# A change to a kernel

A Trainium2 kernel in Tile. Each change is traced through the code before it is run; then its result is given, and at the end why.

## The inputs

From the reference program:

~~~python
D_MODEL = 1024
BATCH = 1
SEQ = 256
DEPTH = 2
D_MIX = D_MODEL
ATT_HEADS = 8
ATT_HEAD_DIM = 64
ATT_WIDTH = ATT_HEADS * ATT_HEAD_DIM
MLSTM_HEADS = 4
MLSTM_HEAD_DIM = 128
MLSTM_WIDTH = MLSTM_HEADS * MLSTM_HEAD_DIM
Q_RANK = 256
N_IDX_HEADS = 8
IDX_DIM = 64
INDEX_TOPK = 256
Q_BLOCK = 128
MLSTM_CHUNK = 64
CONV_WIDTH = 4
FFN_HIDDEN = -(-8 * D_MODEL // (3 * 256)) * 256
ROPE_THETA = 10000.0
EPS = 1e-6
IN_SPLITS = (Q_RANK, ATT_WIDTH, ATT_WIDTH, IDX_DIM, N_IDX_HEADS,
             MLSTM_WIDTH, MLSTM_WIDTH, MLSTM_WIDTH, MLSTM_WIDTH, MLSTM_HEADS, MLSTM_HEADS)
IN_COLS = sum(IN_SPLITS)
kernel_name = "hybrid_dsa_mlstm_sandwich_adaln_block"
_drawn_inputs = setup_inputs
def setup_inputs(seed: int = 0) -> dict:
    key = jax.random.key(seed)
    ks = jax.random.split(key, 24)
    L = DEPTH
    def nrm(k, shape, scale):
        return jax.random.normal(k, shape, jnp.float32) * scale
    def gain(k, shape):
        return 1.0 + 0.05 * jax.random.normal(k, shape, jnp.float32)
    x = nrm(ks[0], (BATCH, SEQ, D_MODEL), 1.0)
    c = nrm(ks[1], (BATCH, D_MODEL), 1.0)
    offsets = jax.random.randint(ks[2], (BATCH, 1), 0, 1024, dtype=jnp.int32)
    positions = (offsets + jnp.arange(SEQ, dtype=jnp.int32)[None, :]).astype(jnp.int32)
    b_fgate = (jnp.linspace(3.0, 6.0, MLSTM_HEADS, dtype=jnp.float32)[None, :]
               + nrm(ks[14], (L, MLSTM_HEADS), 0.1))
    return {
        "x": x,
        "c": c,
        "positions": positions,
        "w_mod": nrm(ks[3], (L, D_MODEL, 6 * D_MODEL), 0.5 * D_MODEL ** -0.5),
        "b_mod": nrm(ks[4], (L, 6 * D_MODEL), 0.01),
        "mix_norm_pre": gain(ks[5], (L, D_MODEL)),
        "mix_norm_post": gain(ks[6], (L, D_MODEL)),
        "w_in": nrm(ks[7], (L, D_MODEL, IN_COLS), D_MODEL ** -0.5),
        "q_latent_norm": gain(ks[8], (L, Q_RANK)),
        "w_q_up": nrm(ks[9], (L, Q_RANK, ATT_WIDTH), Q_RANK ** -0.5),
        "w_qidx_up": nrm(ks[10], (L, Q_RANK, N_IDX_HEADS * IDX_DIM), Q_RANK ** -0.5),
        "conv_w": nrm(ks[11], (L, CONV_WIDTH, 2 * MLSTM_WIDTH), CONV_WIDTH ** -0.5),
        "conv_b": nrm(ks[12], (L, 2 * MLSTM_WIDTH), 0.01),
        "b_igate": nrm(ks[13], (L, MLSTM_HEADS), 0.1),
        "b_fgate": b_fgate,
        "attn_out_norm": gain(ks[15], (L, ATT_WIDTH)),
        "mlstm_out_norm": gain(ks[16], (L, MLSTM_WIDTH)),
        "w_out": nrm(ks[17], (L, D_MIX, D_MODEL), D_MIX ** -0.5),
        "ffn_norm_pre": gain(ks[18], (L, D_MODEL)),
        "ffn_norm_post": gain(ks[19], (L, D_MODEL)),
        "w_gate_up": nrm(ks[20], (L, D_MODEL, 2 * FFN_HIDDEN), D_MODEL ** -0.5),
        "w_down": nrm(ks[21], (L, FFN_HIDDEN, D_MODEL), FFN_HIDDEN ** -0.5),
    }
def setup_inputs(seed=0):
    import zlib
    import numpy as np
    out = dict(_drawn_inputs(seed))
    spreads = {}
    factors = {'conv_b': 24.535,
     'b_igate': 64.0,
     'mlstm_out_norm': 10.975,
     'q_latent_norm': 3.847,
     'attn_out_norm': 5.737,
     'ffn_norm_post': 2.756}
    for name, (base, spread) in spreads.items():
        noise = np.random.default_rng([zlib.crc32(name.encode()), seed]).standard_normal(out[name].shape)
        drawn = base * np.exp(spread * noise) if base else spread * noise
        out[name] = __import__('jax').numpy.asarray(drawn.astype(out[name].dtype))
    for name, factor in factors.items():
        out[name] = (out[name] * factor).astype(out[name].dtype)
    return out
~~~

## The kernel

This version passes the check below. Parts that the changes do not touch are left out, as marked.

~~~python
import math
from contextlib import ExitStack
import numpy as np
import concourse.bass as bass
import concourse.tile as tile
from concourse import mybir
from concourse.masks import make_identity
from concourse._compat import with_exitstack
F32 = mybir.dt.float32
F32R = mybir.dt.float32r
BF16 = mybir.dt.bfloat16
I32 = mybir.dt.int32
AF = mybir.ActivationFunctionType
ALU = mybir.AluOpType
AX = mybir.AxisListType
P = 128
S = 256
NT = S // P
D = 1024
KD = D // P
L = 2
AH, AD = 8, 64
MH, MD = 4, 128
RANK = 256
FFN = 2816
# ... lines 26 to 28 left out
C_CQ, C_KA, C_VA, C_KI = 0, 256, 768, 1280
C_QM, C_KM, C_VM, C_OM, C_IF = 1352, 1864, 2376, 2888, 3400
MASKED = -3.3e38
# ... lines 32 to 39 left out
HEADS = ((0, 2, 4, 6, 1, 3, 5, 7), (0, 2, 1, 3, 4, 6, 5, 7))
SH_M, SC_M, G_M, SH_F, SC_F, G_F = range(6)
ROW_OF = {SC_M: ("Ar", "mix_pre", 1.0), SC_F: ("Ar", "ffn_pre", 1.0), G_M: ("gB", "mix_post", 0.0),
          G_F: ("gB", "ffn_post", 0.0)}
def r3(ap, a):
    return ap.rearrange("p (a b) -> p a b", a=a)
@with_exitstack
def tile_hybrid_decoder(ctx: ExitStack, tc: tile.TileContext, a, out):
    nc = tc.nc
    const = ctx.enter_context(tc.tile_pool(name="const", bufs=1))
    ring = ctx.enter_context(tc.tile_pool(name="ring", bufs=6))
    split = ctx.enter_context(tc.tile_pool(name="split", bufs=5))
    keep = ctx.enter_context(tc.tile_pool(name="keep", bufs=1))
    work = ctx.enter_context(tc.tile_pool(name="work", bufs=2))
    small = ctx.enter_context(tc.tile_pool(name="small", bufs=2))
    psA = ctx.enter_context(tc.tile_pool(name="psA", bufs=4, space=bass.MemoryType.PSUM))
    psB = ctx.enter_context(tc.tile_pool(name="psB", bufs=4, space=bass.MemoryType.PSUM))
    def bankA(name):
        return psA.tile([P, 512], F32, tag="A", name=name)
    def bankB(name):
        return psB.tile([P, 512], F32, tag="B", name=name)
    def t2k(name, dt=F32, n=512):
        return work.tile([P, n], dt, tag="t2k", name=name, bufs=8)
    def load(src, view, name):
        raw = ring.tile([P, 2048], F32, tag="raw", name=name)
# ... lines 65 to 74 stand in the diff
        return hv, lv
    def load_cols(w, c0, name):
        return load(w[:, c0:c0 + 256].rearrange("(k p) n -> p k n", p=P), lambda t: r3(t, 8), name)
    def load_rows(w, r, name):
        return load(w[r * 256:(r + 1) * 256, :].rearrange("(k p) n -> p k n", p=P), lambda t: r3(t, 2), name)
    def mm3(ps, lt, rt, first, last):
        nc.tensor.matmul(ps, lt[0], rt[0], start=first, stop=False)
        nc.tensor.matmul(ps, lt[0], rt[1], start=False, stop=False)
        nc.tensor.matmul(ps, lt[1], rt[0], start=False, stop=last)
# ... lines 84 to 86 left out
    ident = const.tile([P, P], F32, tag="ident", name="ident")
# ... lines 88 to 90 left out
    ones = const.tile([P, 1], F32, tag="ones", name="ones")
    nc.gpsimd.memset(ones, 1.0)
    one4 = ones[:MH, 0:1].to_broadcast([MH, S])
    nc.scalar.activation(crow, crow, AF.Silu)
    pc = bankB("pc")
# ... lines 96 to 124 stand in the diff
        w = load(a["w_mod"][l][c * 256:(c + 1) * 256, b * D:(b + 1) * D].rearrange("(k p) n -> p k n", p=P),
                 lambda t: r3(t, 2), f"wm{l}{b}{c}")
        for kk in range(2):
            k = 2 * c + kk
            if aside:
                o = acc if k == 0 else w[:, kk, :]
                nc.scalar.activation(o, w[:, kk, :], AF.Copy, scale=ccol[:, k:k + 1])
                for n in range(0, D if k else 0, 512):
                    nc.gpsimd.tensor_tensor(acc[:, n:n + 512], acc[:, n:n + 512], o[:, n:n + 512], op=ALU.add)
            elif k == 0:
                nc.vector.tensor_scalar_mul(acc, w[:, kk, :], ccol[:, k:k + 1])
            else:
                nc.vector.scalar_tensor_tensor(acc, w[:, kk, :], ccol[:, k:k + 1], acc, op0=ALU.mult, op1=ALU.add)
        if c == 3:
# ... lines 139 to 150 stand in the diff
        t = small.tile([P, 8], F32, tag=f"A{b}", name=f"A{l}{b}")
        nc.vector.scalar_tensor_tensor(t, mod_of(l, b), add, vec[l][norm], op0=ALU.add, op1=ALU.mult)
        return t
    def as_row(col, tag, nm):
        g = keep.tile([P, D], F32, tag=tag, name=nm)
# ... lines 156 to 167 left out
    def row_rms(halves, nm, between=()):
# ... lines 169 to 176 left out
    def xhalf(i, n):
        return x[:, i, n * 512:(n + 1) * 512]
# ... lines 179 to 186 left out
        return tuple(keep.tile([P, KD, S], F32R, tag=t, name=nm + t) for t in ("hh", "hl"))
    def first_norm(nm):
        xT = [work.tile([P, 4, S], F32, tag="big", name=f"{nm}xT{g}", bufs=3) for g in range(2)]
        for i in range(NT):
            r = row_rms([xhalf(i, 0), xhalf(i, 1)], f"{nm}x{i}")
            for g in range(2):
                xr = t2k(f"{nm}xr{i}{g}")
                nc.vector.tensor_scalar_mul(xr, xhalf(i, g), r)
                ps = bankB(f"{nm}pt{i}{g}")
                for j in range(4):
# ... lines 197 to 229 stand in the diff
        nc.scalar.copy(xs, src)
        pr = bankB(nm + "p")
        nc.tensor.matmul(pr, perm, xs, start=True, stop=True)
        cb = cosT[:, None, :].to_broadcast([P, 2, S])
        sb = sinT[:, None, :].to_broadcast([P, 2, S])
        nc.gpsimd.tensor_tensor(dst, r3(xs, 2), cb, op=ALU.mult)
        b = t2k(nm + "b")
        nc.vector.tensor_mul(r3(b, 2), r3(pr, 2), sb)
# ... lines 238 to 270 stand in the diff
        nc.sync.dma_start(rv[:, :, 72:80], win[:, C_IF:C_IF + 8].rearrange("(k p) n -> p k n", p=P))
        hi, lo = split_half(rv, nm + "wsm")
        ps = bankB(nm + "pki")
        for k in range(KD):
            mm3(ps[:80, :S], (hi[:, k, :], lo[:, k, :]), (h[0][:, k, :], h[1][:, k, :]), k == 0, k == KD - 1)
# ... lines 276 to 283 stand in the diff
        kidx = keep.tile([P, 1, S], F32, tag="kidx", name=nm + "kidx")
        rb = t2k(nm + "kib")
        nc.vector.tensor_mul(kidx[:, 0, :], pr[:, 0:S], cosT)
        nc.vector.tensor_mul(rb[:, :S], pr[:, S:], sinT)
        nc.vector.tensor_add(kidx[:, 0, :], kidx[:, 0, :], rb[:, :S])
        wif = small.tile([P, NT, 16], F32, tag="wif", name=nm + "wif")
        pw = bankB(nm + "pwif")
# ... lines 291 to 305 stand in the diff
        nc.sync.dma_start(rv[:, 1], a["w_q_up"][l].rearrange("(k p) n -> p k n", p=P))
        qT = {}
        for which, name in ((0, "qidx"), (1, "q")):
            qT[name] = keep.tile([P, 4, S], F32, tag=name, name=nm + name)
            uh, ul = split_half(rv[:, which], f"{nm}wup{which}")
# ... lines 311 to 317 left out
            if which == 0:
# ... lines 319 to 323 left out
                rq = small.tile([P, NT], F32, tag="rqm", name=nm + "rqm")
                nc.vector.tensor_scalar(rq, pq[:, 0:NT], EPS, None, op0=ALU.add)
                rq = rsqrt(rq, nm + "rq")
                rs = small.tile([P, NT], F32, tag="rs", name=nm + "rs")
                nc.vector.tensor_scalar(rs, rq, AD ** -0.5, None, op0=ALU.mult)
                wi = small.tile([P, NT, 8], F32, tag="wi", name=nm + "wi")
# ... lines 330 to 335 stand in the diff
            per = 512 // w_
            sc = work.tile([P, S], F32, tag="score", name=f"{nm}sc{i}")
            for h0 in range(0, 8, per):
                ps = bankA(f"{nm}pi{i}{h0}")
                for g in range(per):
                    hd = HEADS[i][h0 + g]
                    b = 64 * (hd % 2)
                    nc.tensor.matmul(ps[:, g * w_:(g + 1) * w_], qT["qidx"][b:b + 64, hd // 2, i * P:(i + 1) * P],
                                     kidx[b:b + 64, 0, :w_], start=True, stop=True)
                rl = t2k(f"{nm}rl{i}{h0}")
                nc.scalar.activation(rl, ps, AF.Relu)
                for g in range(per):
                    hd = HEADS[i][h0 + g]
# ... lines 349 to 353 left out
            nc.gpsimd.affine_select(out=sc[:, i * P:w_], in_=sc[:, i * P:w_], pattern=[[-1, P]], compare_op=ALU.is_ge,
                                    fill=MASKED, base=0, channel_multiplier=1)
            for t in range(NSEL // 8):
                m8 = small.tile([P, 8], F32, tag="m8", name=f"{nm}m8{i}{t}")
                nc.vector.max(out=m8, in_=sc[:, :w_])
                nc.vector.match_replace(out=sc[:, :w_], in_to_replace=m8, in_values=sc[:, :w_], imm_value=TAKEN)
            mk = keep.tile([P, w_], F32, tag=f"mask{i}", name=f"{nm}mk{i}")
            nc.vector.tensor_scalar(mk, sc[:, :w_], 0.5 * (MASKED + TAKEN), OFF, op0=ALU.is_gt, op1=ALU.mult)
# ... lines 362 to 405 stand in the diff
            for j in range(4):
                nc.tensor.transpose(ps[:, j * P:(j + 1) * P], src[:, j * P:(j + 1) * P], ident)
            tk = slice(i * P, (i + 1) * P)
            for j in range(4):
                nc.scalar.activation(cath[:, j0 + j, tk], ps[:, j * P:(j + 1) * P], AF.Identity, scale=gain[:, j:j + 1])
# ... lines 411 to 413 left out
        for i in range(NT):
# ... lines 415 to 418 left out
            for h0 in range(0, 8, 2 * per):
                lm = work.tile([P, 2 * per, w_], F32, tag="big", name=f"{nm}lm{i}{h0}", bufs=3)
                for g0 in range(0, 2 * per, per):
                    ps = bankA(f"{nm}pl{i}{h0}{g0}")
                    for g in range(per):
                        hd = HEADS[i][h0 + g0 + g]
# ... lines 425 to 431 left out
                for g in range(2 * per):
                    hd = HEADS[i][h0 + g]
                    nc.scalar.activation(lm[:, g, :], lm[:, g, :], AF.Exp, bias=mx[:, g:g + 1], accum_out=den[:, hd:hd + 1])
                for g0 in range(0, 2 * per, per):
                    pt = bankA(f"{nm}pT{i}{h0}{g0}")
# ... lines 437 to 442 left out
                    for g in range(per):
                        hd = HEADS[i][h0 + g0 + g]
# ... lines 445 to 454 left out
            nc.vector.tensor_mul(sa, sa, rd)
            nc.vector.tensor_mul(sa, sa, rd)
            nc.vector.tensor_scalar(sa, sa, EPS, None, op0=ALU.add)
            ra = rsqrt(sa, f"{nm}ra{i}")
            nc.vector.tensor_mul(rd, rd, ra)
# ... lines 460 to 521 stand in the diff
            d = small.tile([P, MH], F32, tag="md", name=f"{nm}md{i}")
            nv = numS[:, i, :, MD]
            nc.vector.scalar_tensor_tensor(d, nv, -1.0, nv, op0=ALU.mult, op1=ALU.max)
            nc.vector.tensor_tensor(d, d, uc[:, 1, i, :], op=ALU.max)
            nc.vector.reciprocal(d, d)
            sm = small.tile([P, MH], F32, tag="sm", name=f"{nm}sm{i}")
# ... lines 528 to 534 left out
            mo = t2k(f"{nm}mo{i}")
            for hd in range(MH):
                c = slice(hd * MD, (hd + 1) * MD)
                nc.vector.scalar_tensor_tensor(mo[:, c], numS[:, i, hd, 0:MD], d[:, hd:hd + 1], og[:, i, c],
                                               op0=ALU.mult, op1=ALU.mult)
            to_cat(mo, i, 4, V["mlstm"], f"{nm}cm{i}")
# ... lines 541 to 568 stand in the diff
            up(c + 1)
            between()
            if c < NF - 2:
                down(c)
        down(NF - 2, NF - 1)
        return y
    rowsof = {}
    def stream(blocks, counts, aside=False):
        todo = [(l, b, c) for l, b in blocks for c in range(4)]
        counts = list(counts)
        def some():
            for _ in range(counts.pop(0) if counts else 0):
                l, b, c = todo.pop(0)
                mod_chunk(l, b, c, aside)
                if c == 3 and b in ROW_OF:
# ... lines 584 to 609 stand in the diff
    nc.vector.tensor_scalar_mul(ang, posf, freq)
    nc.vector.tensor_scalar(turns, ang, 1.0 / TWO_PI, ROUND, op0=ALU.mult, op1=ALU.add)
    nc.vector.tensor_scalar(turns, turns, -ROUND, None, op0=ALU.add)
    for part in (PI_HI, PI_MID, PI_LO):
        nc.vector.scalar_tensor_tensor(ang, turns, -part, ang, op0=ALU.mult, op1=ALU.add)
    sinT = const.tile([P, S], F32, tag="sinT", name="sinT")
    cosT = const.tile([P, S], F32, tag="cosT", name="cosT")
    nc.vector.tensor_scalar(posf, ang, PI_IN, -PI_IN, op0=ALU.min, op1=ALU.max)
    nc.scalar.activation(sinT, posf, AF.Sin)
    nc.vector.tensor_scalar(ang, ang, math.pi / 2, None, op0=ALU.add)
    nc.vector.tensor_scalar(turns, ang, math.pi, -TWO_PI, op0=ALU.is_gt, op1=ALU.mult)
# ... lines 621 to 638 stand in the diff
def _shape_constants():
    rot = np.zeros((P, P), np.float32)
    for m in range(P):
        if m % AD < AD // 2:
            rot[m + AD // 2, m] = -1.0
# ... lines 644 to 648 left out
    dup = np.concatenate([eye, eye, rot[:AD, :AD], rot[:AD, :AD]], axis=1)
# ... lines 650 to 665 left out
~~~

## The check

Each version is built for the chip and then run in the instruction-level simulator with its race detector on. The run must end, and the outputs must be finite and agree with the reference within bounds. A version can fail by a data race, a semaphore race, a deadlock, NaN or inf, wrong values, a read of memory that it has not written, or a refusal by the build. The simulator fills memory that was never written with NaN and refuses most reads of bytes that still belong to an earlier tile. Tile gives a tile its slot at its first write; tiles of one tag take their slots in the order in which the code first writes them, while other ready work may be reordered; a deadlock over slots is found when the kernel is built. The race detector takes semaphore waits and drains, with what follows from them, as order. Queue order serves between TensorE's matmuls and transposes, except in the row-tile case below; on another engine it does not order a compute instruction's write after an earlier compute instruction's read, whatever the distance. It also counts as data races, when nothing orders them, two engines on one PSUM bank and 32-partition quadrant, reads included; two matmuls from different row tiles of one tiling mode into one bank and quadrant; and two Pool instructions in which different Q7 cores both read or both write the same 16 partitions, the cores being counted from each operand's start partition. A wait on an engine's compute instruction covers its earlier compute instructions. Most reads of SBUF or PSUM bytes last written under another tensor's name are refused, padding included.

## Change 1, to the kernel above

~~~diff
--- before.py
+++ after.py
@@ -65,10 +65,13 @@
         v = view(raw)
         nc.sync.dma_start(v, src)
         return v
-    def split_half(raw, name, aside=False):
+    def split_half(raw, name, aside=False, tags=None):
         n = raw.shape[1] * raw.shape[2]
-        hi = split.tile([P, 1024], F32R, tag="hi", name=name + "h")
-        lo = split.tile([P, 1024], F32R, tag="lo", name=name + "l")
+        if tags:
+            hi, lo = (keep.tile([P, 1024], F32R, tag=t, name=name + e) for t, e in zip(tags, "hl"))
+        else:
+            hi = split.tile([P, 1024], F32R, tag="hi", name=name + "h")
+            lo = split.tile([P, 1024], F32R, tag="lo", name=name + "l")
         hv, lv = (r3(t[:, :n], raw.shape[1]) for t in (hi, lo))
         nc.scalar.copy(hv, raw)
         (nc.gpsimd if aside else nc.vector).tensor_tensor(lv, raw, hv.bitcast(F32), op=ALU.subtract)
@@ -96,29 +99,33 @@
     nc.tensor.transpose(pc[:, :KD], crow, ident[:KD, :KD])
     ccol = const.tile([P, KD], F32, tag="ccol", name="ccol")
     nc.vector.tensor_copy(ccol, pc[:, :KD])
+    GROUPS = ((("b_mod", 48), ("mix_norm_pre", 8)),
+              (("mix_norm_post", 8), ("ffn_norm_pre", 8), ("ffn_norm_post", 8), ("conv_b", 8), ("attn_out_norm", 4),
+               ("mlstm_out_norm", 4), ("q_latent_norm", 2), ("conv_w", 32)))
     def load_vectors(l):
-        v1 = t2k(f"v1_{l}")[:98, :P]
-        r0 = 0
-        for n, rows in (("b_mod", 48), ("mix_norm_pre", 8), ("mix_norm_post", 8), ("ffn_norm_pre", 8),
-                        ("ffn_norm_post", 8), ("conv_b", 8), ("attn_out_norm", 4), ("mlstm_out_norm", 4),
-                        ("q_latent_norm", 2)):
-            nc.scalar.dma_start(v1[r0:r0 + rows, :], a[n][l].rearrange("(k p) -> k p", p=P))
-            r0 += rows
-        v2 = t2k(f"v2_{l}")[:32, :P]
-        nc.scalar.dma_start(v2, a["conv_w"][l].rearrange("j (k p) -> (j k) p", p=P))
+        vc = const.tile([P, 130], F32, tag="vc", name=f"vc_{l}", bufs=2)
         gb = const.tile([MH, 2], F32, tag="gb", name=f"gb_{l}", bufs=2)
-        nc.scalar.dma_start(gb[:, 0:1], a["b_igate"][l].rearrange("(h o) -> h o", o=1))
-        nc.scalar.dma_start(gb[:, 1:2], a["b_fgate"][l].rearrange("(h o) -> h o", o=1))
-        pv = bankB(f"pvec{l}")
-        nc.tensor.transpose(pv[:, 0:98], v1, ident[:98, :98])
-        nc.tensor.transpose(pv[:, 98:130], v2, ident[:32, :32])
-        vc = const.tile([P, 130], F32, tag="vc", name=f"vc_{l}", bufs=2)
-        nc.vector.tensor_copy(vc, pv[:, :130])
-        return {"b_mod": vc[:, 0:48], "mix_pre": vc[:, 48:56], "mix_post": vc[:, 56:64], "ffn_pre": vc[:, 64:72],
-                "ffn_post": vc[:, 72:80], "conv_b": vc[:, 80:88], "attn": vc[:, 88:92], "mlstm": vc[:, 92:96],
-                "qln": vc[:, 96:98], "conv_w": vc[:, 98:130], "gate_b": gb}
+        vec.append({"b_mod": vc[:, 0:48], "mix_pre": vc[:, 48:56], "mix_post": vc[:, 56:64], "ffn_pre": vc[:, 64:72],
+                    "ffn_post": vc[:, 72:80], "conv_b": vc[:, 80:88], "attn": vc[:, 88:92], "mlstm": vc[:, 92:96],
+                    "qln": vc[:, 96:98], "conv_w": vc[:, 98:130], "gate_b": gb})
+        def group(q):
+            v = t2k(f"v{q}_{l}")[:, :P]
+            r0 = 0
+            for n, rows in GROUPS[q]:
+                src = a[n][l].rearrange("j (k p) -> (j k) p", p=P) if n == "conv_w" else a[n][l].rearrange("(k p) -> k p", p=P)
+                nc.sync.dma_start(v[r0:r0 + rows, :], src)
+                r0 += rows
+            if q:
+                nc.sync.dma_start(gb[:, 0:1], a["b_igate"][l].rearrange("(h o) -> h o", o=1))
+                nc.sync.dma_start(gb[:, 1:2], a["b_fgate"][l].rearrange("(h o) -> h o", o=1))
+            def turn():
+                pv = bankB(f"pvec{l}{q}")
+                nc.tensor.transpose(pv[:, 0:r0], v[:r0, :], ident[:r0, :r0])
+                nc.vector.tensor_copy(vc[:, 56 * q:56 * q + r0], pv[:, 0:r0])
+            return turn
+        return group
     mod, macc, vec = {}, {}, []
-    def mod_chunk(l, b, c, aside=False):
+    def mod_chunk(l, b, c, aside=False, before=None):
         if c == 0:
             macc[l, b] = work.tile([P, D], F32, tag="macc", name=f"macc{l}{b}", bufs=2)
         acc = macc[l, b]
@@ -139,12 +146,12 @@
             if l not in mod:
                 mod[l] = const.tile([P, 48], F32, tag="mod", name=f"mod{l}", bufs=2)
             m = mod[l][:, b * 8:b * 8 + 8]
-            for g in range(2):
-                ps = bankB(f"pm{l}{b}{g}")
-                for j in range(4):
-                    nc.tensor.transpose(ps[:, j * P:(j + 1) * P], acc[:, (4 * g + j) * P:(4 * g + j + 1) * P], ident)
-                nc.vector.tensor_reduce(out=m[:, 4 * g:4 * g + 4], in_=r3(ps, 4), axis=AX.X, op=ALU.add)
-            nc.vector.tensor_add(m, m, vec[l]["b_mod"][:, b * 8:b * 8 + 8])
+            if before:
+                before()
+            ps = bankB(f"pm{l}{b}")
+            for j in range(8):
+                nc.tensor.matmul(ps[:, j:j + 1], acc[:, j * P:(j + 1) * P], ones, start=True, stop=True)
+            nc.vector.tensor_add(m, ps[:, 0:8], vec[l]["b_mod"][:, b * 8:b * 8 + 8])
     def mod_of(l, b):
         return mod[l][:, b * 8:b * 8 + 8]
     def scaled(l, b, norm, add):
@@ -197,33 +204,35 @@
                     nc.tensor.transpose(ps[:, j * P:(j + 1) * P], xr[:, j * P:(j + 1) * P], ident)
                 nc.scalar.copy(xT[g][:, :, i * P:(i + 1) * P], r3(ps, 4))
         return xT
-    def first_h(xT, A, B, nm):
+    def first_h(xT, B, nm):
         hh, hl = new_h(nm)
         for j in range(KD):
-            s = xT[j // 4][:, j % 4, :]
-            nc.scalar.activation(hh[:, j, :], s, AF.Identity, scale=A[:, j:j + 1], bias=B[:, j:j + 1])
-            nc.vector.tensor_scalar(s, s, A[:, j:j + 1], B[:, j:j + 1], op0=ALU.mult, op1=ALU.add)
-            nc.vector.tensor_sub(hl[:, j, :], s, hh[:, j, :].bitcast(F32))
+            nc.scalar.activation(hh[:, j, :], xT[j // 4][:, j % 4, :], AF.Identity, bias=B[:, j:j + 1])
+        for j in range(KD):
+            nc.vector.scalar_tensor_tensor(hl[:, j, :], xT[j // 4][:, j % 4, :], B[:, j:j + 1], hh[:, j, :].bitcast(F32),
+                                           op0=ALU.add, op1=ALU.subtract)
         return hh, hl
     def next_h(y, gB, Arow, B, nm):
         hh, hl = new_h(nm)
+        pts = {}
         for i in range(NT):
             add_normed(y, gB, i, nm)
             r = row_rms([xhalf(i, 0), xhalf(i, 1)], f"{nm}x{i}")
             for g in range(2):
                 xr = t2k(f"{nm}xr{i}{g}")
                 nc.vector.scalar_tensor_tensor(xr, xhalf(i, g), r, Arow[:, g * 512:(g + 1) * 512], op0=ALU.mult, op1=ALU.mult)
-                ps = bankB(f"{nm}pt{i}{g}")
+                ps = pts[i, g] = bankA(f"{nm}pt{i}{g}")
                 for j in range(4):
                     nc.tensor.transpose(ps[:, j * P:(j + 1) * P], xr[:, j * P:(j + 1) * P], ident)
                 tk = slice(i * P, (i + 1) * P)
                 for jj in range(4):
                     j = 4 * g + jj
                     nc.scalar.activation(hh[:, j, tk], ps[:, jj * P:(jj + 1) * P], AF.Identity, bias=B[:, j:j + 1])
-                for jj in range(4):
-                    j = 4 * g + jj
-                    nc.vector.scalar_tensor_tensor(hl[:, j, tk], ps[:, jj * P:(jj + 1) * P], B[:, j:j + 1],
-                                                   hh[:, j, tk].bitcast(F32), op0=ALU.add, op1=ALU.subtract)
+        for i in range(NT):
+            tk = slice(i * P, (i + 1) * P)
+            for j in range(KD):
+                nc.vector.scalar_tensor_tensor(hl[:, j, tk], pts[i, j // 4][:, j % 4 * P:(j % 4 + 1) * P], B[:, j:j + 1],
+                                               hh[:, j, tk].bitcast(F32), op0=ALU.add, op1=ALU.subtract)
         return hh, hl
     def rope(dst, src, nm):
         xs = t2k(nm + "x")
@@ -238,33 +247,59 @@
         nc.vector.tensor_add(dst, dst, r3(b, 2))
     def feat(ps, raw, h, nm, aside=False):
         for m in range(2):
-            w = split_half(raw[:, :, m * P:(m + 1) * P], f"{nm}{m}", aside)
+            w = split_half(raw[:, :, m * P:(m + 1) * P], f"{nm}{m}", aside and m == 1)
             for k in range(KD):
                 mm3(ps[:, m * S:(m + 1) * S], (w[0][:, k, :], w[1][:, k, :]), (h[0][:, k, :], h[1][:, k, :]),
                     k == 0, k == KD - 1)
     def tok(ps, raw, h, nm, aside=False):
-        ws = [split_half(raw[:, 4 * g:4 * g + 4, :], f"{nm}{g}", aside) for g in range(2)]
+        ws = [split_half(raw[:, 4 * g:4 * g + 4, :], f"{nm}{g}", aside and g == 1) for g in range(2)]
         for i in range(NT):
             for k in range(KD):
                 w = ws[k // 4]
                 mm3(ps[:, i * 256:(i + 1) * 256], (h[0][:, k, i * P:(i + 1) * P], h[1][:, k, i * P:(i + 1) * P]),
                     (w[0][:, k % 4, :], w[1][:, k % 4, :]), k == 0, k == KD - 1)
+    EARLY = (("q", "kT"), ("va", "vm"), ("numS", "qidx"), None)
+    def early_split(w, cols, nm):
+        out = []
+        for q, c0 in enumerate(cols):
+            raw = load_cols(w, c0, f"{nm}{q}")
+            out.append([split_half(raw[:, 4 * g:4 * g + 4, :], f"{nm}{q}{g}", tags=EARLY[2 * q + g]) for g in range(2)])
+        return out
+    def tok_early(pss, wss, h):
+        for i in range(NT):
+            tk, o = slice(i * P, (i + 1) * P), slice(i * 256, (i + 1) * 256)
+            for low in range(2):
+                for ps, ws in zip(pss, wss):
+                    for k in range(KD):
+                        hi, lo = (t[:, k % 4, :] for t in ws[k // 4])
+                        if low:
+                            nc.tensor.matmul(ps[:, o], h[1][:, k, tk], hi, start=False, stop=k == KD - 1)
+                        else:
+                            nc.tensor.matmul(ps[:, o], h[0][:, k, tk], hi, start=k == 0, stop=False)
+                            nc.tensor.matmul(ps[:, o], h[0][:, k, tk], lo, start=False, stop=False)
     def rows(y, raws, hs, first, last, nm):
         ws = []
         for j, raw in enumerate(raws):
             for kk in range(2):
                 ws.append((hs[j], split_half(raw[:, kk:kk + 1, :], f"{nm}{j}{kk}")))
         for i in range(NT):
-            for q, ((hh, hl, k0), w) in enumerate(ws):
-                k = k0 + q % 2
-                for n in range(2):
-                    mm3(y[i][n], (hh[:, k, i * P:(i + 1) * P], hl[:, k, i * P:(i + 1) * P]),
-                        (w[0][:, 0, n * 512:(n + 1) * 512], w[1][:, 0, n * 512:(n + 1) * 512]),
-                        first and q == 0, last and q == len(ws) - 1)
-    def mixer(l, h, between):
+            for n0 in range(2 if last else 1):
+                for q, ((hh, hl, k0), w) in enumerate(ws):
+                    k = k0 + q % 2
+                    for n in ((n0,) if last else (0, 1)):
+                        mm3(y[i][n], (hh[:, k, i * P:(i + 1) * P], hl[:, k, i * P:(i + 1) * P]),
+                            (w[0][:, 0, n * 512:(n + 1) * 512], w[1][:, 0, n * 512:(n + 1) * 512]),
+                            first and q == 0, last and q == len(ws) - 1)
+    def mixer(l, h, between, early, hook):
         win, V = a["w_in"][l], vec[l]
         nm = f"m{l}"
         nc.scalar.preload_act_table_set("natural_log_exp_and_others")
+        pvm = [bankB(f"{nm}pvm{g}") for g in range(2)]
+        tok_early(pvm, early, h)
+        vm = keep.tile([P, NT, MH, MD + 1], F32, tag="vm", name=nm + "vm")
+        nc.gpsimd.memset(vm[:, :, :, MD:MD + 1], 1.0)
+        for g in range(2):
+            nc.scalar.copy(vm[:, :, 2 * g:2 * g + 2, 0:MD], pvm[g].rearrange("p (i a b) -> p i a b", i=NT, a=2))
         raw = ring.tile([P, 2048], F32, tag="raw", name=nm + "wsm")
         rv = r3(raw[:, :640], 8)
         nc.sync.dma_start(rv[:, :, 0:72], win[:, C_KI:C_KI + 72].rearrange("(k p) n -> p k n", p=P))
@@ -276,8 +311,16 @@
         xs = t2k(nm + "kix")
         nc.scalar.copy(xs[:80, :S], ps[:80, :S])
         pcq = bankB(nm + "pcq")
-        feat(pcq, load_cols(win, C_CQ, nm + "wcq"), h, nm + "wcq")
-        between()
+        feat(pcq, load_cols(win, C_CQ, nm + "wcq"), h, nm + "wcq", True)
+        sq = t2k(nm + "sq")
+        nc.scalar.activation(sq, pcq, AF.Square, scale=1.0 / 16.0)
+        cqh, cql = (r3(t2k(nm + n, F32R), 2) for n in ("cqh", "cql"))
+        for m in range(2):
+            nc.scalar.activation(cqh[:, m, :], pcq[:, m * S:(m + 1) * S], AF.Identity, scale=V["qln"][:, m:m + 1])
+        for m in range(2):
+            s = pcq[:, m * S:(m + 1) * S]
+            nc.vector.scalar_tensor_tensor(cql[:, m, :], s, V["qln"][:, m:m + 1], cqh[:, m, :].bitcast(F32),
+                                           op0=ALU.mult, op1=ALU.subtract)
         pr = bankB(nm + "kir")
         for m in range(2):
             nc.tensor.matmul(pr[:, m * S:(m + 1) * S], dup[:, m * P:(m + 1) * P], xs[:64, :S], start=True, stop=True)
@@ -291,15 +334,10 @@
         for i in range(NT):
             nc.tensor.transpose(pw[:, i * 80:(i + 1) * 80], xs[:80, i * P:(i + 1) * P], ident[:80, :80])
         nc.vector.tensor_copy(wif, r3(pw[:, :160], 2)[:, :, 64:80])
-        sq = t2k(nm + "sq")
-        nc.scalar.activation(sq, pcq, AF.Square, scale=1.0 / 16.0)
-        cqh, cql = (r3(t2k(nm + n, F32R), 2) for n in ("cqh", "cql"))
-        for m in range(2):
-            nc.scalar.activation(cqh[:, m, :], pcq[:, m * S:(m + 1) * S], AF.Identity, scale=V["qln"][:, m:m + 1])
-        for m in range(2):
-            s = pcq[:, m * S:(m + 1) * S]
-            nc.vector.scalar_tensor_tensor(cql[:, m, :], s, V["qln"][:, m:m + 1], cqh[:, m, :].bitcast(F32),
-                                           op0=ALU.mult, op1=ALU.subtract)
+        kT = keep.tile([P, 4, S], F32, tag="kT", name=nm + "kT")
+        pka = [bankB(f"{nm}pka0")]
+        feat(pka[0], load_cols(win, C_KA, f"{nm}wka0"), h, f"{nm}wka0", True)
+        rope(kT[:, 0:2, :], pka[0], f"{nm}rka0")
         raw = ring.tile([P, 2048], F32, tag="raw", name=nm + "wup")
         rv = raw.rearrange("p (w k n) -> p w k n", w=2, k=2)
         nc.sync.dma_start(rv[:, 0], a["w_qidx_up"][l].rearrange("(k p) n -> p k n", p=P))
@@ -330,6 +368,51 @@
                 for i in range(NT):
                     nc.vector.tensor_scalar(wi[:, i, :], wif[:, i, 0:8], (8 * 64) ** -0.5, rq[:, i:i + 1],
                                             op0=ALU.mult, op1=ALU.mult)
+        pka.append(bankB(f"{nm}pka1"))
+        feat(pka[1], load_cols(win, C_KA + 256, f"{nm}wka1"), h, f"{nm}wka1", True)
+        rope(kT[:, 2:4, :], pka[1], f"{nm}rka1")
+        pg = bankA(nm + "pgt")
+        for i in range(NT):
+            for g in range(2):
+                nc.tensor.transpose(pg[:MH, g * S + i * P:g * S + (i + 1) * P], wif[:, i, 8 + 4 * g:12 + 4 * g], ident)
+        M = keep.tile([MH, S], F32, tag="M", name=nm + "M")
+        ga, gc = (t2k(nm + n) for n in ("ga", "gc"))
+        u, lf, t0 = ga[:MH, 0:S], ga[:MH, S:], gc[:MH, 0:S]
+        gb = V["gate_b"]
+        nc.vector.tensor_scalar(u, pg[:MH, 0:S], gb[:, 0:1], None, op0=ALU.add)
+        nc.vector.tensor_scalar(lf, pg[:MH, S:2 * S], gb[:, 1:2], None, op0=ALU.add)
+        nc.vector.scalar_tensor_tensor(t0, lf, -1.0, lf, op0=ALU.mult, op1=ALU.max)
+        nc.scalar.activation(t0, t0, AF.Exp, scale=-1.0)
+        nc.scalar.activation(t0, t0, AF.Ln, bias=1.0)
+        nc.vector.scalar_tensor_tensor(lf, lf, 0.0, t0, op0=ALU.min, op1=ALU.subtract)
+        nc.vector.tensor_tensor_scan(t0, one4, lf, 0.0, op0=ALU.mult, op1=ALU.add)
+        nc.vector.tensor_sub(u, u, t0)
+        nc.vector.tensor_tensor_scan(M, one4, u, 0.0, op0=ALU.mult, op1=ALU.max)
+        nc.vector.tensor_add(lf, t0, M)
+        pu = bankA(nm + "pu")
+        for i in range(NT):
+            nc.tensor.transpose(pu[:, i * 4:i * 4 + 4], u[:, i * P:(i + 1) * P], ident[:MH, :MH])
+            nc.tensor.transpose(pu[:, 8 + i * 4:12 + i * 4], lf[:, i * P:(i + 1) * P], ident[:MH, :MH])
+        uc = small.tile([P, 2, NT, MH], F32, tag="uc", name=nm + "uc")
+        ucf = uc.rearrange("p a b c -> p (a b c)")
+        nc.vector.tensor_copy(ucf[:, 0:8], pu[:, 0:8])
+        nc.scalar.activation(ucf[:, 8:16], pu[:, 8:16], AF.Exp, scale=-1.0)
+        Ws = []
+        for hp in range(2):
+            pM = bankA(f"{nm}pM{hp}")
+            for j in range(2):
+                nc.tensor.matmul(pM[:, j * S:(j + 1) * S], ident[:MH, 2 * hp + j:2 * hp + j + 1].to_broadcast([MH, P]), M,
+                                 start=True, stop=True)
+            W = work.tile([P, 2, 384], F32, tag="big", name=f"{nm}W{hp}", bufs=3)
+            Ws.append(W)
+            for j in range(2):
+                hd = 2 * hp + j
+                nc.scalar.activation(W[:, j, 0:S], pM[:, j * S:(j + 1) * S], AF.Exp, scale=-1.0, bias=uc[:, 0, 0, hd:hd + 1])
+                nc.scalar.activation(W[:, j, S:S + P], pM[:, j * S + P:(j + 1) * S], AF.Exp, scale=-1.0,
+                                     bias=uc[:, 0, 1, hd:hd + 1])
+            for o in (0, S):
+                nc.gpsimd.affine_select(out=W[:, :, o:o + P], in_=W[:, :, o:o + P], pattern=[[0, 2], [1, P]],
+                                        compare_op=ALU.is_ge, fill=0.0, base=0, channel_multiplier=-1)
         mask = []
         for i in range(NT):
             w_ = P * (i + 1)
@@ -362,44 +445,48 @@
             nc.gpsimd.affine_select(out=mk[:, i * P:w_], in_=mk[:, i * P:w_], pattern=[[-1, P]], compare_op=ALU.is_ge,
                                     fill=OFF, base=0, channel_multiplier=1)
             mask.append(mk)
-        pg = bankA(nm + "pgt")
-        for i in range(NT):
+        conv = {}
+        for which, c0 in ((0, C_QM), (1, C_KM)):
+            conv[which] = keep.tile([P, 4, S], F32, tag=f"conv{which}", name=f"{nm}cv{which}")
             for g in range(2):
-                nc.tensor.transpose(pg[:MH, g * S + i * P:g * S + (i + 1) * P], wif[:, i, 8 + 4 * g:12 + 4 * g], ident)
-        M = keep.tile([MH, S], F32, tag="M", name=nm + "M")
-        ga, gc = (t2k(nm + n) for n in ("ga", "gc"))
-        u, lf, t0 = ga[:MH, 0:S], ga[:MH, S:], gc[:MH, 0:S]
-        gb = V["gate_b"]
-        nc.vector.tensor_scalar(u, pg[:MH, 0:S], gb[:, 0:1], None, op0=ALU.add)
-        nc.vector.tensor_scalar(lf, pg[:MH, S:2 * S], gb[:, 1:2], None, op0=ALU.add)
-        nc.vector.scalar_tensor_tensor(t0, lf, -1.0, lf, op0=ALU.mult, op1=ALU.max)
-        nc.scalar.activation(t0, t0, AF.Exp, scale=-1.0)
-        nc.scalar.activation(t0, t0, AF.Ln, bias=1.0)
-        nc.vector.scalar_tensor_tensor(lf, lf, 0.0, t0, op0=ALU.min, op1=ALU.subtract)
-        nc.vector.tensor_tensor_scan(t0, one4, lf, 0.0, op0=ALU.mult, op1=ALU.add)
-        nc.vector.tensor_sub(u, u, t0)
-        nc.vector.tensor_tensor_scan(M, one4, u, 0.0, op0=ALU.mult, op1=ALU.max)
-        nc.vector.tensor_add(lf, t0, M)
-        pu = bankA(nm + "pu")
-        for i in range(NT):
-            nc.tensor.transpose(pu[:, i * 4:i * 4 + 4], u[:, i * P:(i + 1) * P], ident[:MH, :MH])
-            nc.tensor.transpose(pu[:, 8 + i * 4:12 + i * 4], lf[:, i * P:(i + 1) * P], ident[:MH, :MH])
-        uc = small.tile([P, 2, NT, MH], F32, tag="uc", name=nm + "uc")
-        ucf = uc.rearrange("p a b c -> p (a b c)")
-        nc.vector.tensor_copy(ucf[:, 0:8], pu[:, 0:8])
-        nc.scalar.activation(ucf[:, 8:16], pu[:, 8:16], AF.Exp, scale=-1.0)
-        kT = keep.tile([P, 4, S], F32, tag="kT", name=nm + "kT")
-        for g in range(2):
-            ps = bankB(f"{nm}pka{g}")
-            feat(ps, load_cols(win, C_KA + g * 256, f"{nm}wka{g}"), h, f"{nm}wka{g}")
-            between()
-            rope(kT[:, 2 * g:2 * g + 2, :], ps, f"{nm}rka{g}")
+                ps = bankB(f"{nm}pqk{which}{g}")
+                feat(ps, load_cols(win, c0 + g * 256, f"{nm}wqk{which}{g}"), h, f"{nm}wqk{which}{g}", True)
+                between()
+                for m in range(2):
+                    j = which * 4 + g * 2 + m
+                    s, o = ps[:, m * S:(m + 1) * S], conv[which][:, 2 * g + m, :]
+                    nc.scalar.activation(o, s, AF.Identity, scale=V["conv_w"][:, 24 + j:25 + j], bias=V["conv_b"][:, j:j + 1])
+                for m in range(2):
+                    j = which * 4 + g * 2 + m
+                    s, o = ps[:, m * S:(m + 1) * S], conv[which][:, 2 * g + m, :]
+                    for d in range(1, 4):
+                        tap = 3 - d
+                        nc.vector.scalar_tensor_tensor(o[:, d:], s[:, :S - d], V["conv_w"][:, tap * 8 + j:tap * 8 + j + 1],
+                                                       o[:, d:], op0=ALU.mult, op1=ALU.add)
+                o = conv[which][:, 2 * g:2 * g + 2, :]
+                nc.scalar.activation(o, o, AF.Silu)
         va = keep.tile([P, NT, 512], F32, tag="va", name=nm + "va")
         for g in range(2):
             ps = bankB(f"{nm}pva{g}")
-            tok(ps, load_cols(win, C_VA + g * 256, f"{nm}wva{g}"), h, f"{nm}wva{g}")
+            tok(ps, load_cols(win, C_VA + g * 256, f"{nm}wva{g}"), h, f"{nm}wva{g}", True)
             between()
             nc.scalar.copy(va[:, :, g * 256:(g + 1) * 256], r3(ps, 2))
+        numS = keep.tile([P, NT, MH, MD + 1], F32, tag="numS", name=nm + "numS")
+        for hp in range(2):
+            num = [bankA(f"{nm}num{i}{hp}") for i in range(NT)]
+            for j in range(2):
+                hd, W = 2 * hp + j, Ws[hp][:, j, :]
+                ps = bankB(f"{nm}pqk{hd}")
+                nc.tensor.matmul(ps[:, 0:S], conv[1][:, hd, 0:P], conv[0][:, hd, :], start=True, stop=True)
+                nc.tensor.matmul(ps[:, S:S + P], conv[1][:, hd, P:S], conv[0][:, hd, P:S], start=True, stop=True)
+                nc.vector.scalar_tensor_tensor(W, ps[:, :384], MD ** -0.5, W, op0=ALU.mult, op1=ALU.mult)
+                c = slice(j * (MD + 1), (j + 1) * (MD + 1))
+                nc.tensor.matmul(num[0][:, c], W[:, 0:P], vm[:, 0, hd, :], start=True, stop=True)
+                nc.tensor.matmul(num[1][:, c], W[:, P:S], vm[:, 0, hd, :], start=True, stop=False)
+                nc.tensor.matmul(num[1][:, c], W[:, S:S + P], vm[:, 1, hd, :], start=False, stop=True)
+            for i in range(NT):
+                nc.scalar.copy(numS[:, i, 2 * hp:2 * hp + 2, :], r3(num[i][:, :2 * (MD + 1)], 2))
+            between()
         cath, catl = new_h(nm + "cat")
         def to_cat(src, i, j0, gain, nm_):
             ps = bankA(nm_ + "p")
@@ -460,62 +547,10 @@
             ao = t2k(f"{nm}ao{i}")
             nc.vector.tensor_mul(r3(ao, 8), r3(po, 8), rd[:, :, None].to_broadcast([P, 8, 64]))
             to_cat(ao, i, 0, V["attn"], f"{nm}ca{i}")
-        conv = {}
-        for which, c0 in ((0, C_QM), (1, C_KM)):
-            conv[which] = keep.tile([P, 4, S], F32, tag=f"conv{which}", name=f"{nm}cv{which}")
-            for g in range(2):
-                ps = bankB(f"{nm}pqk{which}{g}")
-                feat(ps, load_cols(win, c0 + g * 256, f"{nm}wqk{which}{g}"), h, f"{nm}wqk{which}{g}")
-                between()
-                for m in range(2):
-                    j = which * 4 + g * 2 + m
-                    s, o = ps[:, m * S:(m + 1) * S], conv[which][:, 2 * g + m, :]
-                    nc.scalar.activation(o, s, AF.Identity, scale=V["conv_w"][:, 24 + j:25 + j], bias=V["conv_b"][:, j:j + 1])
-                for m in range(2):
-                    j = which * 4 + g * 2 + m
-                    s, o = ps[:, m * S:(m + 1) * S], conv[which][:, 2 * g + m, :]
-                    for d in range(1, 4):
-                        tap = 3 - d
-                        nc.vector.scalar_tensor_tensor(o[:, d:], s[:, :S - d], V["conv_w"][:, tap * 8 + j:tap * 8 + j + 1],
-                                                       o[:, d:], op0=ALU.mult, op1=ALU.add)
-                o = conv[which][:, 2 * g:2 * g + 2, :]
-                nc.scalar.activation(o, o, AF.Silu)
-        vm = keep.tile([P, NT, MH, MD + 1], F32, tag="vm", name=nm + "vm")
-        nc.gpsimd.memset(vm[:, :, :, MD:MD + 1], 1.0)
-        for g in range(2):
-            ps = bankB(f"{nm}pvm{g}")
-            tok(ps, load_cols(win, C_VM + g * 256, f"{nm}wvm{g}"), h, f"{nm}wvm{g}")
-            between()
-            nc.scalar.copy(vm[:, :, 2 * g:2 * g + 2, 0:MD], ps.rearrange("p (i a b) -> p i a b", i=NT, a=2))
-        numS = keep.tile([P, NT, MH, MD + 1], F32, tag="numS", name=nm + "numS")
-        for hp in range(2):
-            num = [bankB(f"{nm}num{i}{hp}") for i in range(NT)]
-            pM = bankB(f"{nm}pM{hp}")
-            for j in range(2):
-                nc.tensor.matmul(pM[:, j * S:(j + 1) * S], ident[:MH, 2 * hp + j:2 * hp + j + 1].to_broadcast([MH, P]), M,
-                                 start=True, stop=True)
-            for j in range(2):
-                hd = 2 * hp + j
-                ps = bankB(f"{nm}pqk{hd}")
-                nc.tensor.matmul(ps[:, 0:S], conv[1][:, hd, 0:P], conv[0][:, hd, :], start=True, stop=True)
-                nc.tensor.matmul(ps[:, S:S + P], conv[1][:, hd, P:S], conv[0][:, hd, P:S], start=True, stop=True)
-                W = work.tile([P, 384], F32, tag="W", name=f"{nm}W{hd}")
-                nc.scalar.activation(W[:, 0:S], pM[:, j * S:(j + 1) * S], AF.Exp, scale=-1.0, bias=uc[:, 0, 0, hd:hd + 1])
-                nc.scalar.activation(W[:, S:S + P], pM[:, j * S + P:(j + 1) * S], AF.Exp, scale=-1.0, bias=uc[:, 0, 1, hd:hd + 1])
-                for o in (0, S):
-                    nc.gpsimd.affine_select(out=W[:, o:o + P], in_=W[:, o:o + P], pattern=[[1, P]], compare_op=ALU.is_ge,
-                                            fill=0.0, base=0, channel_multiplier=-1)
-                nc.vector.scalar_tensor_tensor(W, ps[:, :384], MD ** -0.5, W, op0=ALU.mult, op1=ALU.mult)
-                c = slice(j * (MD + 1), (j + 1) * (MD + 1))
-                nc.tensor.matmul(num[0][:, c], W[:, 0:P], vm[:, 0, hd, :], start=True, stop=True)
-                nc.tensor.matmul(num[1][:, c], W[:, P:S], vm[:, 0, hd, :], start=True, stop=False)
-                nc.tensor.matmul(num[1][:, c], W[:, S:S + P], vm[:, 1, hd, :], start=False, stop=True)
-            for i in range(NT):
-                nc.scalar.copy(numS[:, i, 2 * hp:2 * hp + 2, :], r3(num[i][:, :2 * (MD + 1)], 2))
         og = keep.tile([P, NT, 512], F32, tag="qidx", name=nm + "og")
         for g in range(2):
             ps = bankB(f"{nm}pom{g}")
-            tok(ps, load_cols(win, C_OM + g * 256, f"{nm}wom{g}"), h, f"{nm}wom{g}")
+            tok(ps, load_cols(win, C_OM + g * 256, f"{nm}wom{g}"), h, f"{nm}wom{g}", True)
             between()
             nc.scalar.activation(og[:, :, g * 256:(g + 1) * 256], r3(ps, 2), AF.Sigmoid)
         for i in range(NT):
@@ -541,28 +576,40 @@
         y = [[bankA(f"{nm}y{i}{n}") for n in range(2)] for i in range(NT)]
         for r in (0, 2):
             raws = [load_rows(a["w_out"][l], q, f"{nm}wo{q}") for q in (r, r + 1)]
+            if r:
+                hook()
             rows(y, raws, [(cath, catl, 2 * q) for q in (r, r + 1)], r == 0, r == 2, f"{nm}wo{r}")
         return y
-    def ffn(l, h, between):
+    def ffn(l, h, between, early, hook):
         nm = f"f{l}"
         gu, dn = a["w_gate_up"][l], a["w_down"][l]
         y = [[bankA(f"{nm}y{i}{n}") for n in range(2)] for i in range(NT)]
         hid = {}
         def up(c):
-            pg = bankB(f"{nm}pg{c}")
-            feat(pg, load_cols(gu, c * 256, f"{nm}wg{c}"), h, f"{nm}wg{c}")
-            pu = bankB(f"{nm}pu{c}")
-            feat(pu, load_cols(gu, FFN + c * 256, f"{nm}wu{c}"), h, f"{nm}wu{c}")
+            pg, pu = bankB(f"{nm}pg{c}"), bankB(f"{nm}pu{c}")
+            if c == 0:
+                tok_early((pg, pu), early, h)
+            else:
+                feat(pg, load_cols(gu, c * 256, f"{nm}wg{c}"), h, f"{nm}wg{c}")
+                feat(pu, load_cols(gu, FFN + c * 256, f"{nm}wu{c}"), h, f"{nm}wu{c}")
             s = t2k(f"{nm}s{c}")
             nc.scalar.activation(s, pg, AF.Silu)
             t = t2k(f"{nm}t{c}")
             nc.vector.tensor_mul(t, pu, s)
             th = keep.tile([P, 2, 2, S], F32R, tag=f"conv{c % 2}", name=f"{nm}th{c}")
+            if c == 0:
+                t, tt = bankB(f"{nm}pt{c}"), t
+                for m in range(2):
+                    for i in range(NT):
+                        nc.tensor.transpose(t[:, m * S + i * P:m * S + (i + 1) * P],
+                                            tt[:, i * 256 + m * P:i * 256 + (m + 1) * P], ident)
             nc.scalar.copy(th[:, 0], r3(t, 2))
             nc.vector.tensor_sub(th[:, 1], r3(t, 2), th[:, 0].bitcast(F32))
             hid[c] = (th[:, 0], th[:, 1], 0)
         def down(*cs):
             raws = [load_rows(dn, c, f"{nm}wd{c}") for c in cs]
+            if len(cs) > 1:
+                hook()
             rows(y, raws, [hid.pop(c) for c in cs], cs[0] == 0, cs[-1] == NF - 1, f"{nm}wd{cs[0]}")
         up(0)
         for c in range(NF - 1):
@@ -584,26 +631,15 @@
                     tag, norm, add = ROW_OF[b]
                     rowsof[l, b] = as_row(scaled(l, b, norm, add), tag, f"row{l}{b}")
         return some
-    during = [(stream([(0, G_M), (0, SC_F), (0, SH_F)], [1] * 12, True),
+    during = [(stream([(0, G_M), (0, SC_F), (0, SH_F)], [1] * 12),
                stream([(0, G_F), (1, SC_M), (1, SH_M), (1, G_M)], [0, 0] + [2] * 8)),
-              (stream([(1, SC_F), (1, SH_F)], [0, 0] + [1] * 8, True), stream([(1, G_F)], [0, 0] + [1] * 4))]
-    nc.sync.dma_start(x, a["x"][0].rearrange("(i p) d -> p i d", p=P))
-    vec.append(load_vectors(0))
-    xT = first_norm("n0")
-    for c in range(4):
-        mod_chunk(0, SC_M, c)
-    A0 = scaled(0, SC_M, "mix_pre", 1.0)
-    for c in range(4):
-        mod_chunk(0, SH_M, c)
-    h = first_h(xT, A0, mod_of(0, SH_M), "n0")
-    perm = const.tile([P, P], F32, tag="perm", name="perm")
-    nc.scalar.dma_start(perm, a["rot"])
-    dup = const.tile([AD, 2 * P], F32, tag="dup", name="dup")
-    nc.scalar.dma_start(dup, a["dup"])
+              (stream([(1, SC_F), (1, SH_F)], [1] * 8), stream([(1, G_F)], [0, 0] + [1] * 4))]
+    posi = t2k("posi", I32, S)
+    nc.scalar.dma_start(posi, bass.AP(tensor=a["positions"].tensor, offset=a["positions"].offset, ap=[[0, P], [1, S]]))
     freq = const.tile([P, 1], F32, tag="freq", name="freq")
     nc.scalar.dma_start(freq, a["freq"])
-    posi = t2k("posi", I32, S)
-    nc.scalar.dma_start(posi, bass.AP(tensor=a["positions"].tensor, offset=a["positions"].offset, ap=[[0, P], [1, S]]))
+    nc.sync.dma_start(x, a["x"][0].rearrange("(i p) d -> p i d", p=P))
+    turns_of = [load_vectors(0)]
     angt, ang2 = t2k("angt"), t2k("ang2")
     posf, ang, turns = angt[:, :S], angt[:, S:], ang2[:, :S]
     nc.vector.tensor_copy(posf, posi)
@@ -621,18 +657,47 @@
     nc.vector.tensor_add(ang, ang, turns)
     nc.vector.tensor_scalar(ang, ang, PI_IN, -PI_IN, op0=ALU.min, op1=ALU.max)
     nc.scalar.activation(cosT, ang, AF.Sin)
+    xT = first_norm("n0")
+    first = turns_of[0](0)
+    for c in range(4):
+        mod_chunk(0, SC_M, c, before=first if c == 3 else None)
+    A0 = scaled(0, SC_M, "mix_pre", 1.0)
+    for j in range(KD):
+        s = xT[j // 4][:, j % 4, :]
+        nc.gpsimd.tensor_scalar(s, s, A0[:, j:j + 1], None, op0=ALU.mult)
+    for c in range(4):
+        mod_chunk(0, SH_M, c)
+    early = early_split(a["w_in"][0], (C_VM, C_VM + 256), "m0wvm")
+    rest = turns_of[0](1)
+    perm = const.tile([P, P], F32, tag="perm", name="perm")
+    nc.sync.dma_start(perm, a["rot"])
+    dup = const.tile([AD, 2 * P], F32, tag="dup", name="dup")
+    nc.sync.dma_start(dup, a["dup"])
+    h = first_h(xT, mod_of(0, SH_M), "n0")
+    rest()
     for l in range(L):
-        y = mixer(l, h, during[l][0])
+        nxt = {}
+        def to_ffn():
+            nxt["w"] = early_split(a["w_gate_up"][l], (0, FFN), f"f{l}we")
+        def to_mixer():
+            if l + 1 < L:
+                nxt["w"] = early_split(a["w_in"][l + 1], (C_VM, C_VM + 256), f"m{l + 1}wvm")
+        if l + 1 < L:
+            turns_of.append(load_vectors(1))
+        y = mixer(l, h, during[l][0], early, to_ffn)
         h = next_h(y, rowsof[l, G_M], rowsof[l, SC_F], mod_of(l, SH_F), f"nf{l}")
-        if l == 0:
-            vec.append(load_vectors(1))
-        y = ffn(l, h, during[l][1])
+        if l + 1 < L:
+            for q in range(2):
+                turns_of[1](q)()
+        y = ffn(l, h, during[l][1], nxt["w"], to_mixer)
         if l + 1 < L:
             h = next_h(y, rowsof[l, G_F], rowsof[l + 1, SC_M], mod_of(l + 1, SH_M), f"nm{l}")
+            early = nxt["w"]
         else:
             for i in range(NT):
                 add_normed(y, rowsof[l, G_F], i, "last")
-                nc.sync.dma_start(out[0, i * P:(i + 1) * P, :], x[:, i, :])
+                for n in range(2):
+                    nc.sync.dma_start(out[0, i * P:(i + 1) * P, n * 512:(n + 1) * 512], xhalf(i, n))
 _INS = ["x", "c", "positions", "w_mod", "b_mod", "mix_norm_pre", "mix_norm_post", "w_in", "q_latent_norm", "w_q_up",
         "w_qidx_up", "conv_w", "conv_b", "b_igate", "b_fgate", "attn_out_norm", "mlstm_out_norm", "w_out",
         "ffn_norm_pre", "ffn_norm_post", "w_gate_up", "w_down"]
~~~

### Trace

1. Hunks in order.
- `split_half`: optional `tags` put hi/lo in `keep` (bufs=1).
- `load_vectors`: two groups, a delayed `turn()`, `vc` columns 0:56 and 56:130.
- `mod_chunk`: eight matmuls against `ones` replace transposes and a reduce.
- `first_h`: the A scale moves to Pool, in place on xT.
- `next_h`: four `pts` tiles in bankA.
- `feat`/`tok`: the second split goes aside. `early_split`, `tok_early` and `EARLY` are new. `rows` gets an n0 loop.
- `mixer`: vm first, then cq, kT0, q, kT1, gates, Ws (tag "big"), masks, conv, va, numS, attention, og.
- `ffn`: chunk 0 is token-major with transposes. Hooks, `during`, the start and the main loop change.

2. Vector groups. Group 0 holds 48+8 = 56 rows. Group 1 holds 8+8+8+8+4+4+2+32 = 74, so `vc[:, 56:130]`. conv_w starts at 56+42 = 98, which matches `vc[:, 98:130]`. Is b_mod there at its first use? `before()` runs ahead of `tensor_add(m, ps[:, 0:8], ...)`, and mix_pre (48:56) is in group 0. `rest()` runs before mixer 0 reads qln, conv and gate_b. For layer 1, `turns_of[1](q)()` is traced before ffn 0, whose stream is the first reader of `vec[1]`. `vec.append` for layer 1 precedes mixer 0, and that mixer's stream names only layer 0.

3. mod matmuls: out[m,0] = sum over p of acc[p, jP+m] * 1, the same value as before. Each `start=True` clears bits and not data (the Trainium skill, PSUM), and each column is a complete group. The DVE add has one PSUM input. Legal and equal.

4. First h. Pool computes xT*A0 in SBUF; ACT adds B into hh; DVE forms (s+B)-hh. This agrees with the old formula apart from rounding. `A0` is written before the Pool ops, and xT has no other reader.

5. Early tiles. (q=0,g=0) goes to ("q","kT"); (0,1) to ("va","vm"); (1,0) to ("numS","qidx"); (1,1) to the split ring. Each is 4096 bytes, and the later tenants take 4096 or 4128 under the same tags. In the mixer, `tok_early` is their only reader and precedes every new writer of those tags. Does the hook at r=2 collide with og (tag qidx) or numS? Their last reads feed `mo`, traced earlier, and need nothing from the hook. In ffn the hook runs after `up(0)` has consumed the tiles; hid uses conv0/conv1.

6. Split ring, bufs=5. At r=2 the hook takes one hi and one lo, and `rows` then makes four of each: 1+4 = 5. The held one is freed by `tok_early` in ffn 0, and nothing in `next_h` splits. The call `down(9,10)` gives the same 5. Raw ring: two rows raws plus two early raws are 4 of 6. The early raws are freed by splits into tags whose old tenants are finished. No cycle shows.

7. `tok_early` flags. For i=0 the region is 0:256: k=0 starts, the high passes accumulate, the low pass stops at k=7. Region 256:512 starts only after region 0 is complete, so the clear of the whole bank's bits loses nothing. pg and pu are different banks. TensorE keeps matmul order.

8. ffn chunk 0. tt is [token, i*256 + hidden]. The transpose of `tt[:, i*256+m*P ...]` lands at `m*S+i*P`, which is the hidden-major layout th expects. Banks pg, pu and pt make 3 of 4 B slots. The early columns 0 and FFN match gate and up.

9. `rows` with last: n0=0 runs all q, then n0=1. `first` is False in both last calls (r=2, and cs[0]=9). Each bank gets its stop at the last q.

10. `next_h` banks. y owns all four A slots. `add_normed(y, gB, 0)` consumes y[0], freeing two for pts[0,*]; i=1 frees the other two. hl needs hh, pts and B only. The next y is written in ffn `down(0)`, after pts is read. This closes on the order in the i loop.

11. Ws. Two "big" tiles of three are held from the gates to numS. The masks use "score"; lm comes after numS. Is the select right? With pattern `[[0,2],[1,P]]` and multiplier -1 the value is f-p for both j, as before. `uc` and `M` are written before. In numS, num takes 2 A slots and pqk B slots; the accumulation groups within num[1] close one after another.

12. t2k, 8 slots: kix, sq, cqh, cql, kib, rka0x, rka0b are 7 before the q ropes. kix is freed by the pw transposes, kib and both rka0 tiles by TensorE, DVE and Pool work that needs no later t2k tile. ga and gc come after the queries. All progress.

13. cath takes tag "hh" while the wom `tok` still reads h after `to_cat` is traced. Its first write waits for those reads. The wom work needs raw, split and B slots, plus og in qidx, already free after the scores. At most the to_cat banks of i=0 and i=1 wait in A. Conv and vm have moved ahead of it, so less work is behind that wait.

14. The stream counts. Layer 0 needs 12 calls of `between` in the mixer: G_M, SC_F and SH_F, four chunks each, one per call. Printed calls after the change: conv 4, va 2, numS 2, og 2 = 10. With only 10, SH_F chunks 2 and 3 would never run, and `mod_of(0, SH_F)` would be read unwritten in `next_h`. Lines 411 to 454 of the attention loop are partly left out; one call per i there would make exactly 12. The printed lines do not settle it. Before the change 13 were printed for 12 counts, so they say nothing either way. Layer 1 needs 8 and has at least 10. ffn has ten calls for [0,0]+[2]*8, unchanged.

15. Pool splits. `aside and m == 1` gives Pool SBUF operands only, all starting at partition 0, so each core keeps its own partitions. PSUM is not touched by Pool in the new lines; xT, W and raw are SBUF.

16. Space: tag "W" (2 x 1536 bytes) goes away, "big" stays at its 4096 maximum, and the keep tags hardly grow. The change brings no limit nearer.

17. Weighing. The only open place is the count of `between` calls in layer 0, which would give a read of unwritten mod columns if the attention loop has none. The new call after numS and the retuned layer-1 list point to a total that was counted. Slots, accumulation flags, layouts and vector columns all close. The riskiest new access is the reuse of the six keep tags, closed by `tok_early` standing before every later writer. The forecast is a pass, with G as the alternative.

Verdict before the run: it passes the check (chance of passing: 66 in 100).

### Result

The version read memory that it had not written, or went out of bounds.

~~~text
RuntimeError: Attempt to read data for sbuf tensor mod0_193 (id: 42) accessed memory that's uninitialized
~~~

## Trying a fix

Step 14 found it: `mod0` in the message is layer 0's modulation tile. Ten printed `between` calls take ten of twelve chunks, so the SH_F columns 24:32 stay unwritten when `next_h` reads them; the attention loop likely has no call. The ten calls must carry twelve chunks.

~~~diff
--- before.py
+++ after.py
@@ -632,5 +632,5 @@
                     rowsof[l, b] = as_row(scaled(l, b, norm, add), tag, f"row{l}{b}")
         return some
-    during = [(stream([(0, G_M), (0, SC_F), (0, SH_F)], [1] * 12),
+    during = [(stream([(0, G_M), (0, SC_F), (0, SH_F)], [1] * 8 + [2] * 2),
                stream([(0, G_F), (1, SC_M), (1, SH_M), (1, G_M)], [0, 0] + [2] * 8)),
               (stream([(1, SC_F), (1, SH_F)], [1] * 8), stream([(1, G_F)], [0, 0] + [1] * 4))]
~~~

Eight single chunks finish G_M and SC_F where they finished before; the two calls at `og` take SH_F in pairs, so its columns are written before `next_h`. Each pair adds two raw tiles, freed by DVE work, and one more B bank at the end, beside `pom1`. SH_F builds no row. Left-out calls would do no harm. The remaining risk is a second fault in the later code that the stopped run had not reached. Chance of passing: 84 in 100.

The patched version passed the check.

The pass confirms that all twelve chunks now run before `next_h` reads SH_F; the patched version was not run on a chip. It also bears out the try's guess at left-out lines: the failure allows fewer than twelve calls, and the pass needs at least ten. The patch cures the fault and gives up no part of the change; the last two calls carry two chunks each. Layer 1's list already fits.

## Why change 1 failed

The deciding rule is that every chunk must have run before its column of `mod[l]` is read. It comes from the code: `stream` takes one entry of `counts` per call of `between()`, and only `if c == 3:` writes the columns. The refusal of unwritten bytes comes from the check. Before the change, 13 printed calls for 12 entries protected the list. A chip would be harmed too: by the code, the shift would be whatever SBUF held, giving wrong values (not run).

The trace in hindsight. Step 14 computed the exact consequence: with ten calls, "SH_F chunks 2 and 3 would never run". It set this aside with "so they say nothing either way", and step 17 leaned on "a total that was counted".

The difference was not taken. The diff removes five calls (cq 1, kT 2, vm 2) and adds two after numS, a net loss of three, where the printed margin was one. The list kept its 12 entries. That should have outweighed a supposed pair of calls in the attention loop.

The retuned layer-1 list was taken as a sign of care. `[1] * 8` fits ten calls and says nothing about layer 0. The patched version's ten entries, which sum to 12, passed.

To carry over. When a change moves, adds or removes calls that each consume one entry of a work list, recount the calls against the entries for every layer, and check that the last chunk runs before its result is read.
